# A change to a kernel

A Trainium2 kernel in Tile. Each change is traced through the code before it is run; then its result is given, and at the end why.

## The inputs

From the reference program:

~~~python
D_MODEL = 1024
BATCH = 1
SEQ = 1024
DEPTH = 1
DEC_BATCH = 8
DEC_SEQ = 1
PAST_LEN = 8192
PAGE_SIZE = 128
N_META = 16
D_MIX = D_MODEL
HG_WIDTH = D_MIX // 2
HG_HEAD_DIM = 128
HG_HEADS = HG_WIDTH // HG_HEAD_DIM
HG_CHUNK = 64
SSM_WIDTH = D_MIX - HG_WIDTH
SSM_HEAD_DIM = 64
SSM_HEADS = SSM_WIDTH // SSM_HEAD_DIM
SSM_GROUPS = 2
SSM_STATE = 128
SSM_CHUNK = 128
CONV_WIDTH = 4
CONV_DIM = SSM_WIDTH + 2 * SSM_GROUPS * SSM_STATE
D_FF = 2816
D_IN_PROJ = 4 * HG_WIDTH + SSM_WIDTH + CONV_DIM + SSM_HEADS
SPLITS = (HG_WIDTH, 2 * HG_WIDTH, 3 * HG_WIDTH, 4 * HG_WIDTH,
          4 * HG_WIDTH + SSM_WIDTH, 4 * HG_WIDTH + SSM_WIDTH + CONV_DIM)
EPS = 1e-6
kernel_name = 'hymba_hgrn2_mamba2_macaron_step'
_drawn_inputs = setup_inputs
def setup_inputs(seed: int = 0) -> dict:
    key = jax.random.key(seed)
    ks = jax.random.split(key, 32)
    f32 = jnp.float32
    def nrm(k, shape, scale):
        return scale * jax.random.normal(k, shape, f32)
    L = DEPTH
    dt0 = jnp.exp(jax.random.uniform(ks[20], (L, SSM_HEADS), f32, math.log(1e-3), math.log(1e-1)))
    return {
        'x_prompt': nrm(ks[0], (BATCH, SEQ, D_MODEL), 1.0),
        'x_sample': nrm(ks[1], (DEC_BATCH, DEC_SEQ, D_MODEL), 1.0),
        'state_hgrn': nrm(ks[2], (L, DEC_BATCH, HG_HEADS, HG_HEAD_DIM, HG_HEAD_DIM), 0.3),
        'state_ssm': nrm(ks[3], (L, DEC_BATCH, SSM_HEADS, SSM_HEAD_DIM, SSM_STATE), 0.1),
        'state_conv': nrm(ks[4], (L, DEC_BATCH, CONV_WIDTH - 1, CONV_DIM), 1.0),
        'meta_tokens': nrm(ks[5], (N_META, D_MODEL), 1.0),
        'lb_logits': nrm(ks[6], (L + 1, HG_WIDTH), 0.5),
        'norm_ffn1': 1.0 + nrm(ks[7], (L, D_MODEL), 0.02),
        'w_ffn1_gate': nrm(ks[8], (L, D_MODEL, D_FF), D_MODEL ** -0.5),
        'w_ffn1_up': nrm(ks[9], (L, D_MODEL, D_FF), D_MODEL ** -0.5),
        'w_ffn1_down': nrm(ks[10], (L, D_FF, D_MODEL), D_FF ** -0.5),
        'norm_mix': 1.0 + nrm(ks[11], (L, D_MODEL), 0.02),
        'w_in': nrm(ks[12], (L, D_MODEL, D_IN_PROJ), D_MODEL ** -0.5),
        'hg_norm': 1.0 + nrm(ks[13], (L, HG_WIDTH), 0.02),
        'conv_w': nrm(ks[14], (L, CONV_WIDTH, CONV_DIM), CONV_WIDTH ** -0.5),
        'conv_b': nrm(ks[15], (L, CONV_DIM), 0.01),
        'dt_bias': dt0 + jnp.log(-jnp.expm1(-dt0)),
        'a_log': jnp.log(jax.random.uniform(ks[21], (L, SSM_HEADS), f32, 1.0, 16.0)),
        'd_skip': 1.0 + nrm(ks[16], (L, SSM_HEADS), 0.1),
        'ssm_norm': 1.0 + nrm(ks[17], (L, SSM_WIDTH), 0.02),
        'w_out': nrm(ks[18], (L, D_MIX, D_MODEL), D_MIX ** -0.5),
        'norm_ffn2': 1.0 + nrm(ks[19], (L, D_MODEL), 0.02),
        'w_ffn2_gate': nrm(ks[22], (L, D_MODEL, D_FF), D_MODEL ** -0.5),
        'w_ffn2_up': nrm(ks[23], (L, D_MODEL, D_FF), D_MODEL ** -0.5),
        'w_ffn2_down': nrm(ks[24], (L, D_FF, D_MODEL), D_FF ** -0.5),
        'norm_final': 1.0 + nrm(ks[25], (D_MODEL,), 0.02),
    }
def setup_inputs(seed=0):
    import zlib
    import numpy as np
    out = dict(_drawn_inputs(seed))
    spreads = {}
    factors = {'norm_ffn1': 4.262,
     'hg_norm': 8.0,
     'conv_b': 4.043,
     'ssm_norm': 5.452,
     'norm_ffn2': 8.0,
     'norm_final': 2.804}
    for name, (base, spread) in spreads.items():
        noise = np.random.default_rng([zlib.crc32(name.encode()), seed]).standard_normal(out[name].shape)
        drawn = base * np.exp(spread * noise) if base else spread * noise
        out[name] = __import__('jax').numpy.asarray(drawn.astype(out[name].dtype))
    for name, factor in factors.items():
        out[name] = (out[name] * factor).astype(out[name].dtype)
    return out
~~~

## The kernel

This version passes the check below. Parts that the changes do not touch are left out, as marked.

~~~python
import math
from contextlib import ExitStack
import concourse.bass as bass
import concourse.tile as tile
from concourse import mybir
from concourse.masks import make_identity
from concourse._compat import with_exitstack
F32 = mybir.dt.float32
F32R = mybir.dt.float32r
U8 = mybir.dt.uint8
AF = mybir.ActivationFunctionType
ALU = mybir.AluOpType
PSUM = bass.MemoryType.PSUM
DRAM = bass.MemoryType.DRAM
P = 128
D = 1024
KT = D // P
NM = 16
SEQ = 1024
TP = NM + SEQ
NS = 8
T = TP + NS
DFF = 2816
EPS = 1e-6
CHUNKS = [(0, 350), (350, 350), (700, 348)]
CW = 350
SW = 1056
NH = 4
SLOTS = {"x": 16, "u": 12, "s": 8}
NC = 9
CT = [(128 * c, 128) for c in range(8)] + [(1024, 16)]
LEVELS = [1, 2, 4, 8, 16, 32, 64]
C_Q, C_F, C_I, C_G, C_Z, C_X, C_DT = 0, 512, 1024, 1536, 2048, 2560, 3584
class Pack:
    def __init__(self, K, tag="s"):
        self.K = K
        self.tag = tag
        self.left = 0
    def tile(self, shape, dt=F32):
        n = 1
        for s in shape[1:]:
            n *= s
        if n > self.left:
            self.cur = self.K.slot(self.tag)
            self.left = SW
        t = self.cur[: shape[0], SW - self.left : SW - self.left + n]
        self.left -= n
        if len(shape) == 3:
            t = t.rearrange("p (a b) -> p a b", a=shape[1])
        elif len(shape) == 4:
            t = t.rearrange("p (a b c) -> p a b c", a=shape[1], b=shape[2])
        return t
class Core:
    def __init__(self, ctx, tc):
# ... lines 55 to 57 left out
        self.const = ent(tc.tile_pool(name="const", bufs=1))
        self.wraw = ent(tc.tile_pool(name="wraw", bufs=3))
        self.wsp = ent(tc.tile_pool(name="wsp", bufs=3))
        self.tmp = ent(tc.tile_pool(name="tmp", bufs=2))
        self.sml = ent(tc.tile_pool(name="sml", bufs=2))
        self.acc = ent(tc.tile_pool(name="acc", bufs=4, space=PSUM))
        self.mis = ent(tc.tile_pool(name="mis", bufs=4, space=PSUM))
        self.dram = ent(tc.tile_pool(name="dr", bufs=1, space=DRAM))
        self.big = ent(tc.tile_pool(name="big", bufs=1))
        self.n = 0
    def uid(self, s):
        self.n += 1
        return f"{s}_{self.n}"
    def slot(self, tag, w=SW, dt=F32):
        t = self.big.tile([P, SW], dt, tag=tag, name=self.uid(tag), bufs=SLOTS[tag])
        return t[:, :w]
    def t(self, w=CW, tag="t", bufs=7):
        t = self.tmp.tile([P, CW], F32, tag=tag, name=self.uid(tag), bufs=bufs)
        return t[:, :w]
    def psum(self):
        return self.acc.tile([P, 512], F32, tag="acc", name=self.uid("acc"))
    def psm(self):
        return self.mis.tile([P, 512], F32, tag="mis", name=self.uid("mis"))
    def pack(self, tag="s"):
        return Pack(self, tag)
    def weights(self, ap):
        nk, nc_ = ap.shape[1], ap.shape[2]
        raw = self.wraw.tile([P, 1024], F32, tag="raw", name=self.uid("raw"))
        src = raw.rearrange("p (k c) -> p k c", k=nk)
        self.nc.sync.dma_start(src, ap)
        hi = self.wsp.tile([P, 1024], F32R, tag="whi", name=self.uid("whi"))
        lo = self.wsp.tile([P, 1024], F32R, tag="wlo", name=self.uid("wlo"))
        hv = hi[:, : nk * nc_].rearrange("p (k c) -> p k c", k=nk)
        lv = lo[:, : nk * nc_].rearrange("p (k c) -> p k c", k=nk)
        self.nc.scalar.copy(hv, src)
        self.nc.vector.tensor_sub(lv, src, hv.bitcast(F32))
        return hv, lv
    def mm3(self, ps, whi, wlo, xhi, xlo, first, last):
        mm = self.nc.tensor.matmul
        mm(ps, whi, xhi, start=first, stop=False)
        mm(ps, whi, xlo, start=False, stop=False)
        mm(ps, wlo, xhi, start=False, stop=last)
    def rstd(self, out, ps, w):
        nc = self.nc
        r = self.t(w)
        q = self.t(w)
        nc.scalar.activation(q, ps, AF.Ln, bias=self.eps)
        nc.scalar.activation(r, q, AF.Exp, scale=-0.5, bias=self.lna)
        nc.vector.scalar_tensor_tensor(q, r, -1.0, r, ALU.mult, ALU.mult)
        nc.vector.scalar_tensor_tensor(q, ps, EPS, q, ALU.add, ALU.mult)
        nc.vector.scalar_tensor_tensor(out, q, 3.0 * 2.0 ** (-2.0 / 3.0), r, ALU.add, ALU.mult)
def norm_square(K, h, k, c, sq):
    c0, w = CHUNKS[c]
    nc = K.nc
    hs = h[k][:, c0 : c0 + w]
    if k == 0:
        nc.scalar.activation(sq[:, :w], hs, AF.Square)
    else:
        t = K.t(w)
        nc.scalar.activation(t, hs, AF.Square)
        nc.gpsimd.tensor_add(sq[:, :w], sq[:, :w], t)
def norm_finish(K, h, c, sq, wcol):
    c0, w = CHUNKS[c]
    cs = slice(c0, c0 + w)
    nc = K.nc
    ps = K.psm()
    nc.tensor.matmul(ps[:, :w], K.ones[D], sq[:, :w], start=True, stop=True)
    r = K.t(w)
    K.rstd(r, ps[:, :w], w)
    for k in range(KT):
        xn = K.t(w)
        nc.vector.scalar_tensor_tensor(xn, h[k][:, cs], wcol[:, k : k + 1], r, ALU.mult, ALU.mult)
        nc.scalar.copy(K.xhi[k][:, cs], xn)
        nc.vector.tensor_sub(K.xlo[k][:, cs], xn, K.xhi[k][:, cs].bitcast(F32))
def new_x(K):
    K.xhi, K.xlo = [], []
    for k in range(KT):
        K.xhi.append(K.slot("x", dt=F32R))
        K.xlo.append(K.slot("x", dt=F32R))
def new_sq(K):
    return [K.t(tag="sq", bufs=3) for c in range(3)]
def proj(K, wh, wl, evac, chunks=(0, 1, 2)):
    for c in chunks:
        c0, w = CHUNKS[c]
        ps = K.psum()[: wh.shape[2], :w]
        for k in range(KT):
            K.mm3(ps, wh[:, k], wl[:, k], K.xhi[k][:, c0 : c0 + w], K.xlo[k][:, c0 : c0 + w], k == 0, k == KT - 1)
        evac(c0, w, ps)
def proj_first(K, units):
    for c in (0, 1):
        for wh, wl, evac in units:
            proj(K, wh, wl, evac, (c,))
    for wh, wl, evac in units:
        proj(K, wh, wl, evac, (2,))
def ffn(K, h, wg, wu, wd, after):
    nc = K.nc
    NG = DFF // 256
    wgv = wg.rearrange("(k p) c -> p k c", p=P)
    wuv = wu.rearrange("(k p) c -> p k c", p=P)
    wdv = wd.rearrange("(g j p) c -> g p j c", p=P, j=2)
    def gateup(g):
        hh, hl = [], []
        for j in range(2):
            hh.append(K.slot("u", dt=F32R))
            hl.append(K.slot("u", dt=F32R))
        for j in range(2):
            fs = slice((2 * g + j) * P, (2 * g + j + 1) * P)
            ss = {}
            def ev_g(c0, w, ps):
                ss[c0] = K.t(w)
                nc.scalar.activation(ss[c0], ps, AF.Silu)
            def ev_u(c0, w, ps):
                hd = ss[c0]
                nc.vector.tensor_mul(hd, ps, hd)
                hiv = hh[j][:, c0 : c0 + w]
                nc.scalar.copy(hiv, hd)
                nc.vector.tensor_sub(hl[j][:, c0 : c0 + w], hd, hiv.bitcast(F32))
            units = [(*K.weights(wgv[:, :, fs]), ev_g), (*K.weights(wuv[:, :, fs]), ev_u)]
            if g == 0 and j == 0:
                proj_first(K, units)
            else:
                for un in units:
                    proj(K, *un)
        return hh, hl
    def down(g, hh, hl, last):
        sp = [K.weights(wdv[g, :, :, q * 512 : (q + 1) * 512]) for q in range(2)]
        def one(o, c):
            c0, w = CHUNKS[c]
            dh, dl = sp[o // 4]
            f = (o % 4) * P
            ps = K.psum()
            for j in range(2):
                K.mm3(ps[:, :w], dh[:, j, f : f + P], dl[:, j, f : f + P], hh[j][:, c0 : c0 + w], hl[j][:, c0 : c0 + w], j == 0, j == 1)
            hs = h[o][:, c0 : c0 + w]
            nc.vector.scalar_tensor_tensor(hs, ps[:, :w], 0.5, hs, ALU.mult, ALU.add)
        if not last:
            for o in range(KT):
                for c in range(3):
                    one(o, c)
        else:
            for c in range(3):
                for o in range(KT):
                    one(o, c)
                    after(o, c)
    prev = None
    for g in range(NG):
        cur = gateup(g)
        if prev is not None:
            down(g - 1, *prev, False)
        prev = cur
    down(NG - 1, *prev, True)
def constants(K, a):
    nc = K.nc
    cst = K.const
    K.ident = cst.tile([P, P], F32, name="ident")
    make_identity(nc, K.ident)
    K.ones = {}
    for n in (1, P, 256, D):
        K.ones[n] = cst.tile([P, P], F32, name=f"ones{n}")
        nc.vector.memset(K.ones[n], 1.0 / n)
    K.eps = cst.tile([P, 1], F32, name="eps")
    nc.vector.memset(K.eps, EPS)
    K.lna = cst.tile([P, 1], F32, name="lna")
    nc.vector.memset(K.lna, -math.log(2.0) / 3.0)
    rows = {"norm_ffn1": 8, "norm_mix": 8, "norm_ffn2": 8, "conv_w": 32, "conv_b": 8, "hg_norm": 4, "ssm_norm": 4, "lb_logits": 8}
    off = {}
    n = 0
    prm = K.t(P)
    for name, r in rows.items():
        off[name] = (n, r)
        nc.sync.dma_start(prm[n : n + r, :], a[name].rearrange("l (k p) -> (l k) p" if len(a[name].shape) == 2 else "l j (k p) -> (l j k) p", p=P))
        n += r
    ps = K.psm()
    nc.tensor.transpose(ps[:, :n], prm[:n, :], K.ident[:n, :n])
    K.col = cst.tile([P, n], F32, name="col")
    nc.vector.tensor_copy(K.col, ps[:, :n])
    K.pc = {name: K.col[:, o : o + r] for name, (o, r) in off.items()}
def constants_mix(K, a):
    nc = K.nc
    cst = K.const
    K.tri = cst.tile([P, P], F32, name="tri")
    nc.gpsimd.affine_select(K.tri, K.ones[1], pattern=[[1, P]], compare_op=ALU.is_ge, fill=0.0, base=0, channel_multiplier=-1)
    K.mid = cst.tile([P, P], U8, name="mid")
    nc.gpsimd.tensor_copy(K.mid, K.ident)
    K.mask = {}
    for m in LEVELS:
        nb = 64 // m
        f = K.sml.tile([P, 64], F32, tag="mf", name=K.uid("mf"))
        fv = f.rearrange("p (b i) -> p b i", i=m)
        on = K.ones[1][:, :64].rearrange("p (b i) -> p b i", i=m)
        nc.gpsimd.affine_select(fv, on, pattern=[[-2 * m, nb], [0, m]], compare_op=ALU.is_ge, fill=0.0, base=0, channel_multiplier=1)
        nc.gpsimd.affine_select(fv, fv, pattern=[[2 * m, nb], [0, m]], compare_op=ALU.is_ge, fill=0.0, base=m - 1, channel_multiplier=-1)
        u = cst.tile([P, 64], U8, name=f"mask{m}")
        nc.gpsimd.tensor_copy(u, f)
        K.mask[m] = u
    l0, l1 = K.pc["lb_logits"][:, 0:4], K.pc["lb_logits"][:, 4:8]
    e = K.sml.tile([P, 12], F32, tag="lbe", name="lbe", bufs=1)
# ... lines 255 to 258 left out
    nc.vector.tensor_add(e[:, 8:12], e[:, 0:4], e[:, 4:8])
    nc.vector.reciprocal(e[:, 8:12], e[:, 8:12])
    K.lb = cst.tile([P, 4], F32, name="lb")
    K.oml = cst.tile([P, 4], F32, name="oml")
    nc.vector.tensor_mul(K.lb, e[:, 0:4], e[:, 8:12])
    nc.vector.tensor_scalar(K.oml, K.lb, -1.0, 1.0, ALU.mult, ALU.add)
    K.dtb = cst.tile([P, 8], F32, name="dtb")
    nc.gpsimd.dma_start(K.dtb, a["dt_bias"].to_broadcast([P, 8]))
    K.an = cst.tile([P, 8], F32, name="an")
    nc.gpsimd.dma_start(K.an, a["a_log"].to_broadcast([P, 8]))
    nc.scalar.activation(K.an, K.an, AF.Exp)
    nc.vector.tensor_scalar_mul(K.an, K.an, -1.0)
    K.dcol = cst.tile([P, 4], F32, name="dcol")
    for hf in range(2):
        nc.gpsimd.dma_start(K.dcol[64 * hf : 64 * hf + 64, :], a["d_skip"].rearrange("l (j f) -> f l j", f=2)[hf].to_broadcast([64, 4]))
    K.sel16 = cst.tile([16, 8], F32, name="sel16")
    s2 = K.sml.tile([16, 8], F32, tag="s2", name="s2", bufs=1)
    nc.gpsimd.affine_select(K.sel16, K.ones[1][:16, :8], pattern=[[-1, 8]], compare_op=ALU.is_equal, fill=0.0, base=0, channel_multiplier=1)
    nc.gpsimd.affine_select(s2, K.ones[1][:16, :8], pattern=[[-1, 8]], compare_op=ALU.is_equal, fill=0.0, base=-8, channel_multiplier=1)
    nc.gpsimd.tensor_add(K.sel16, K.sel16, s2)
def load_input(K, a, h, sqs):
    nc = K.nc
    toks = [(0, 16, a["meta_tokens"])]
    for i in range(8):
        toks.append((16 + 128 * i, 128, a["x_prompt"][0, 128 * i : 128 * (i + 1), :]))
    toks.append((TP, NS, a["x_sample"].rearrange("b s d -> (b s) d")))
    done = 0
    for i, (t0, n, src) in enumerate(toks):
        xt = K.slot("u", w=D)
        (nc.scalar if i % 2 else nc.sync).dma_start(xt[:n], src)
        for q in range(2):
            ps = K.psm()
            for k in range(4):
                nc.tensor.transpose(ps[:, k * P : k * P + n], xt[:n, (4 * q + k) * P : (4 * q + k + 1) * P], K.ident[:n, :n])
            for k in range(4):
                if k % 2:
                    nc.scalar.copy(h[4 * q + k][:, t0 : t0 + n], ps[:, k * P : k * P + n])
                else:
                    nc.vector.tensor_copy(h[4 * q + k][:, t0 : t0 + n], ps[:, k * P : k * P + n])
        while done < 3 and sum(CHUNKS[done]) <= t0 + n:
            for k in range(KT):
                norm_square(K, h, k, done, sqs[done])
            norm_finish(K, h, done, sqs[done], K.pc["norm_ffn1"])
            done += 1
def ssm_project(K, a, o):
    nc = K.nc
    wv = a["w_in"][0].rearrange("(k p) c -> p k c", p=P)
    pc = K.pc
    rw = K.sml.tile([P, KT, 8], F32, tag="rdt", name="rdt", bufs=1)
    nc.gpsimd.dma_start(rw, wv[:, :, C_DT : C_DT + 8])
    wd = K.sml.tile([P, KT, 16], F32R, tag="wdt", name="wdt", bufs=1)
    nc.scalar.copy(wd[:, :, 0:8], rw)
    nc.vector.tensor_sub(wd[:, :, 8:16], rw, wd[:, :, 0:8].bitcast(F32))
    dtT = K.slot("u", w=T)[:16]
    def proj_dt(c):
        c0, w = CHUNKS[c]
        ps = K.psum()
        for k in range(KT):
            nc.tensor.matmul(ps[:16, :w], wd[:, k], K.xhi[k][:, c0 : c0 + w], start=k == 0, stop=False)
            nc.tensor.matmul(ps[:16, :w], wd[:, k], K.xlo[k][:, c0 : c0 + w], start=False, stop=k == KT - 1)
        nc.scalar.copy(dtT[:, c0 : c0 + w], ps[:16, :w])
    sc = K.slot("u", w=D)[:24]
    nc.sync.dma_start(sc, a["state_conv"].rearrange("l b j c -> (l b j) c"))
    ps = K.psm()
    for k in range(8):
        nc.tensor.transpose(ps[:, 24 * k : 24 * k + 24], sc[:, k * P : (k + 1) * P], K.ident[:24, :24])
    K.st = K.pack()
    sb = K.st.tile([P, 8, 8, 3])
    nc.vector.tensor_copy(sb.rearrange("p k b j -> p (k b j)"), ps[:, :192])
    nc.sync.dma_start(o["conv_sample"][0, :, 0:2, :], a["state_conv"][0, :, 1:3, :])
    K.xs = []
    def unit(k):
        rt = K.slot("u", w=T + 3)
        nc.gpsimd.memset(rt[:, 0:3], 0.0)
        left = [3]
        def ev(c0, w, ps):
            nc.scalar.copy(rt[:, 3 + c0 : 3 + c0 + w], ps)
            left[0] -= 1
            if left[0] == 0:
                conv(k, rt)
        return (*K.weights(wv[:, :, C_X + k * P : C_X + (k + 1) * P]), ev)
    def conv(k, rt):
# ... lines 341 to 351 left out
        pr = K.psm()
        nc.tensor.transpose(pr[:11, :P], rt[:, TP : TP + 11], K.ident)
        cr = K.sml.tile([16, P], F32, tag="cr", name=K.uid("cr"))
# ... lines 355 to 359 left out
        for un in first:
            proj(K, *un, (c,))
        proj_dt(c)
    for un in first:
# ... lines 364 to 368 left out
def ssm_decay(K, dtT):
    nc = K.nc
    ps = K.psm()
    for c, (t0, n) in enumerate(CT):
        nc.tensor.matmul(ps[:n, 8 * c : 8 * c + 8], dtT[:, t0 : t0 + n], K.sel16, start=True, stop=True)
    nc.tensor.matmul(ps[:8, 72:80], dtT[:, TP:T], K.sel16, start=True, stop=True)
    st = K.st
    def small(name):
        return st.tile([P, 80])
    K.dt = small("dt")
# ... lines 379 to 401 left out
    K.da = da
# ... lines 403 to 407 left out
    K.cum = small("cum")
# ... lines 409 to 411 left out
    last = small("last")
    nc.vector.tensor_copy(last[:, 0:72], pc_[:, 128:200])
    K.wdec = small("wdec")
# ... lines 415 to 418 left out
    K.ecl = small("ecl")
# ... lines 420 to 422 left out
    ct = st.tile([72, P])
    nc.vector.tensor_copy(ct, pt[:72, :P])
    K.cumd = K.dram.tile([72, P], F32, name="cumd")
    nc.sync.dma_start(K.cumd, ct)
def ssm_scan(K, a, o):
    nc = K.nc
    st = K.st
    hts = K.pack()
    hbuf = [hts.tile([P, 512]) for _ in range(2)]
    xs, B, C = K.xs[0:4], K.xs[4:6], K.xs[6:8]
    hT = None
    for c, (t0, n) in enumerate(CT):
# ... lines 435 to 438 left out
        ec, bt, cbm = tk.tile([P, 4, P]), tk.tile([P, 256]), tk.tile([P, 2, P])
        cs = slice(t0, t0 + n)
# ... lines 441 to 459 left out
        for hh in range(8):
# ... lines 461 to 464 left out
        py = K.psm()
        for hh in range(8):
# ... lines 467 to 479 left out
        ps = K.psm()
# ... lines 481 to 496 left out
    expd = ex.tile([8, 4, P])
    o8 = ex.tile([8, 512])
    nc.gpsimd.memset(o8, 1.0)
    nc.gpsimd.affine_select(expd.rearrange("h j (f p) -> h j f p", f=2), o8.rearrange("h (j f p) -> h j f p", j=4, f=2), pattern=[[-2, 4], [-1, 2], [0, 64]], compare_op=ALU.is_equal, fill=0.0, base=0, channel_multiplier=1)
    st = K.pack()
# ... lines 502 to 504 left out
    dT = st.tile([8, 16])
# ... lines 506 to 510 left out
    dec = st.tile([P, 4, 8])
    dx = st.tile([P, 4, 8])
    ys = st.tile([P, 4, 8])
# ... lines 514 to 516 left out
    pr = K.psm()
    for i in range(4):
        nc.tensor.transpose(pr[:8, i * P : (i + 1) * P], (B + C)[i][:, TP:T], K.ident)
    br = st.tile([8, 512])
    nc.scalar.copy(br, pr[:8])
    bd = K.dram.tile([8, 512], F32, name="sbd")
# ... lines 523 to 528 left out
        rows = s[:, 512:1024].rearrange("p (i n) -> p i n", i=4)
        nc.sync.dma_start(sb, sv[0, b])
        nc.sync.dma_start(s[:, 512:1024], bd[b : b + 1, :].to_broadcast([P, 512]))
        jk = K.t(P)
# ... lines 533 to 537 left out
    for j in range(4):
        nc.vector.scalar_tensor_tensor(xs[j][:, TP:T], xs[j][:, TP:T], K.dcol[:, j : j + 1], ys[:, j], ALU.mult, ALU.add)
    K.y = xs
def ssm_gate(K, a):
    nc = K.nc
    wv = a["w_in"][0].rearrange("(k p) c -> p k c", p=P)
    for g in range(2):
        ca = C_Z + 2 * g * P
        for i in range(2):
            y = K.y[2 * g + i]
            def ev(c0, w, ps):
                t = K.t(w)
                nc.scalar.activation(t, ps, AF.Silu)
                nc.vector.tensor_mul(y[:, c0 : c0 + w], y[:, c0 : c0 + w], t)
            proj(K, *K.weights(wv[:, :, ca + i * P : ca + (i + 1) * P]), ev)
        ya, yb = K.y[2 * g], K.y[2 * g + 1]
        for c0, w in CHUNKS:
            cs = slice(c0, c0 + w)
            s0, s1 = K.t(w), K.t(w)
            nc.scalar.activation(s0, ya[:, cs], AF.Square)
            nc.scalar.activation(s1, yb[:, cs], AF.Square)
            nc.vector.tensor_add(s0, s0, s1)
            ps = K.psm()[:, :w]
            nc.tensor.matmul(ps, K.ones[256], s0, start=True, stop=True)
            r = K.t(w)
            K.rstd(r, ps, w)
            for i in range(2):
                y = K.y[2 * g + i]
                nc.vector.scalar_tensor_tensor(y[:, cs], y[:, cs], K.pc["ssm_norm"][:, 2 * g + i : 2 * g + i + 1], r, ALU.mult, ALU.mult)
def hgrn_project(K, a, hd, which):
    nc = K.nc
    wv = a["w_in"][0].rearrange("(k p) c -> p k c", p=P)
    cols = {"q": C_Q, "f": C_F, "v": C_I, "g": C_G}
    lb, oml = K.lb[:, hd : hd + 1], K.oml[:, hd : hd + 1]
    out = {}
    def ev_q(c0, w, ps):
        nc.scalar.activation(out["q"][:, c0 : c0 + w], ps, AF.Silu)
    def ev_f(c0, w, ps):
        f, k = out["f"][:, c0 : c0 + w], out["k"][:, c0 : c0 + w]
        nc.scalar.activation(f, ps, AF.Sigmoid)
        nc.scalar.activation(k, ps, AF.Sigmoid, scale=-1.0)
        nc.vector.tensor_scalar(f, f, oml, lb, ALU.mult, ALU.add)
        nc.vector.tensor_scalar(k, k, oml, None, ALU.mult)
    def ev_v(c0, w, ps):
        nc.scalar.copy(out["v"][:, c0 : c0 + w], ps)
    def ev_g(c0, w, ps):
        nc.scalar.activation(out["g"][:, c0 : c0 + w], ps, AF.Silu)
# ... lines 585 to 591 left out
def hgrn_scan(K, a, o, hd, u):
    nc = K.nc
    q, f, kg, v = u["q"], u["f"], u["k"], u["v"]
    def small(tag, r, w=P):
        return K.sml.tile([r, w], F32, tag=tag, name=K.uid(tag), bufs=1)
# ... lines 597 to 600 left out
        ps = K.psm()
# ... lines 602 to 605 left out
    ps = K.psm()
# ... lines 607 to 610 left out
    vd = K.dram.tile([8, P], F32, name=K.uid("vd"))
    nc.sync.dma_start(vd, vs8)
    qs = small("qs", P, 24)
    for i, src in enumerate((q, f, kg)):
# ... lines 615 to 622 left out
    pv = pp.rearrange("p (c t) -> p c t", c=8)
    s8 = K.psm()
    for half in range(2):
        ps = K.psm()
# ... lines 627 to 633 left out
    for li, m in enumerate(LEVELS):
        nb = 64 // m
        w = TP if m < 16 else 1024
        ps = K.psm()
# ... lines 638 to 652 left out
        fn = fp.tile([P, n])
# ... lines 654 to 660 left out
        ps = K.psm()
# ... lines 662 to 665 left out
    ps = K.psm()
# ... lines 667 to 672 left out
        cc = range(4 * part, min(4 * part + 4, NC))
# ... lines 674 to 699 left out
    for b0 in (0, 4):
        dec = K.slot("s")
        sb = dec[:, 0:512].rearrange("p (b v) -> p b v", b=4)
        vb = dec[:, 512:1024].rearrange("p (b v) -> p b v", b=4)
        nc.sync.dma_start(sb, a["state_hgrn"][0, b0 : b0 + 4, hd].rearrange("b k v -> k b v"))
        nc.sync.dma_start(vb, vd[b0 : b0 + 4].partition_broadcast(P))
        for i in range(4):
            b = b0 + i
            nc.scalar.activation(sb[:, i], sb[:, i], AF.Copy, scale=qs[:, 8 + b : 9 + b])
            nc.vector.scalar_tensor_tensor(sb[:, i], vb[:, i], qs[:, 16 + b : 17 + b], sb[:, i], ALU.mult, ALU.add)
            nc.tensor.matmul(po8[:, 16 + b : 17 + b], sb[:, i], qs[:, b : b + 1], start=True, stop=True)
        nc.sync.dma_start(o["hgrn_sample"][0, b0 : b0 + 4, hd].rearrange("b k v -> k b v"), sb)
    pieces.append((po8, 1024, 24))
    return pieces
def hgrn_out(K, hd, pieces, g):
    nc = K.nc
    for ps, c0, w in pieces:
        cs = slice(c0, c0 + w)
        sq = K.pack()
        s2, r = sq.tile([P, 512]), sq.tile([P, 512])
        nc.scalar.activation(s2[:, :w], ps[:, :w], AF.Square)
        pr = K.psm()
        nc.tensor.matmul(pr[:, :w], K.ones[P], s2[:, :w], start=True, stop=True)
        for b0 in range(0, w, 256):
            bs = slice(b0, min(b0 + 256, w))
            K.rstd(r[:, bs], pr[:, bs], bs.stop - b0)
        nc.vector.scalar_tensor_tensor(r[:, :w], ps[:, :w], K.pc["hg_norm"][:, hd : hd + 1], r[:, :w], ALU.mult, ALU.mult)
        nc.vector.tensor_mul(g[:, cs], r[:, :w], g[:, cs])
def out_operand(K, src, tag):
    nc = K.nc
    hi, lo = K.slot(tag, T, F32R), K.slot(tag, T, F32R)
    nc.scalar.copy(hi, src)
    nc.vector.tensor_sub(lo, src, hi.bitcast(F32))
    return hi, lo
def out_proj(K, a, h, half, ops, after):
    nc = K.nc
    wv = a["w_out"][0].rearrange("(s k p) c -> s p k c", p=P, s=2)[half]
    for cc in range(2):
        for q in range(2):
            f0 = cc * 512 + q * 256
            wh, wl = K.weights(wv[:, :, f0 : f0 + 256])
            for oo in range(2):
                ot = 4 * cc + 2 * q + oo
                for c, (c0, w) in enumerate(CHUNKS):
                    cs = slice(c0, c0 + w)
                    ps = K.psum()
                    for k in range(4):
                        hi, lo = ops[k]
                        K.mm3(ps[:, :w], wh[:, k, oo * P : (oo + 1) * P], wl[:, k, oo * P : (oo + 1) * P], hi[:, cs], lo[:, cs], k == 0, k == 3)
                    nc.vector.tensor_add(h[ot][:, cs], h[ot][:, cs], ps[:, :w])
                    if after is not None:
                        after(ot, c)
def final(K, a, o, h, nf, i):
    nc = K.nc
    t0, n = (16 + 128 * i, 128) if i < 8 else (TP, NS)
    pss = []
    ssq = K.sml.tile([P, 4], F32, tag="ssq", name=K.uid("ssq"))
    for q in range(2):
        ps = K.psm()
        for k in range(4):
            nc.tensor.transpose(ps[:n, k * P : (k + 1) * P], h[4 * q + k][:, t0 : t0 + n], K.ident)
        jk = K.slot("u", w=512)
        nc.scalar.activation(jk[:n], ps[:n], AF.Square, accum_out=ssq[:n, q : q + 1])
        pss.append(ps)
    nc.vector.tensor_add(ssq[:n, 0:1], ssq[:n, 0:1], ssq[:n, 1:2])
    nc.vector.tensor_scalar(ssq[:n, 0:1], ssq[:n, 0:1], 1.0 / D, EPS, ALU.mult, ALU.add)
    nc.scalar.activation(ssq[:n, 1:2], ssq[:n, 0:1], AF.Sqrt)
    nc.vector.reciprocal(ssq[:n, 1:2], ssq[:n, 1:2])
    nc.vector.tensor_mul(ssq[:n, 2:3], ssq[:n, 1:2], ssq[:n, 1:2])
    nc.vector.tensor_mul(ssq[:n, 2:3], ssq[:n, 2:3], ssq[:n, 0:1])
    nc.vector.tensor_scalar(ssq[:n, 2:3], ssq[:n, 2:3], -0.5, 1.5, ALU.mult, ALU.add)
    nc.vector.tensor_mul(ssq[:n, 1:2], ssq[:n, 1:2], ssq[:n, 2:3])
    yt = K.slot("u", w=D)
    for q in range(2):
        qs = slice(512 * q, 512 * q + 512)
        nc.vector.scalar_tensor_tensor(yt[:n, qs], pss[q][:n], ssq[:n, 1:2], nf[:n, qs], ALU.mult, ALU.mult)
    dst = o["y_prompt"][0, 128 * i : 128 * i + 128, :] if i < 8 else o["y_sample"].rearrange("b s d -> (b s) d")
    nc.sync.dma_start(dst, yt[:n])
@with_exitstack
def body(ctx, tc, a, o):
    nc = tc.nc
    K = Core(ctx, tc)
    dbg = o.get("dbg")
    def dump(tiles, w=T):
        for k, t in enumerate(tiles):
            nc.gpsimd.dma_start(dbg[k * P : (k + 1) * P, :w], t[:, :w])
    constants(K, a)
    h = [K.slot("s", w=T) for k in range(KT)]
    new_x(K)
    load_input(K, a, h, new_sq(K))
    hd_ = K.dram.tile([D, T], F32, name="hspill")
    sqs = new_sq(K)
    hx = []
    def after1(k, c):
        norm_square(K, h, k, c, sqs[c])
        if c == 2:
            nc.sync.dma_start(hd_[k * P : (k + 1) * P, :], h[k])
        if k == KT - 1:
            if c == 0:
                new_x(K)
            norm_finish(K, h, c, sqs[c], K.pc["norm_mix"])
    ffn(K, h, a["w_ffn1_gate"][0], a["w_ffn1_up"][0], a["w_ffn1_down"][0], after1)
    if "h1" in o:
        nc.gpsimd.dma_start(o["h1"], hd_)
    constants_mix(K, a)
    md = K.dram.tile([D, T], F32, name="mspill")
    def spill(i, t):
        nc.sync.dma_start(md[i * P : (i + 1) * P, :], t)
    def operand(i, tag):
        t = K.slot("s" if tag == "x" else "u", w=T)
        nc.sync.dma_start(t, md[i * P : (i + 1) * P, :])
        return out_operand(K, t, tag)
    ssm_project(K, a, o)
    ssm_scan(K, a, o)
    for hd in range(NH):
# ... lines 815 to 822 left out
        spill(hd, u["g"])
    if "mix" in o:
        nc.sync.dma_start(o["mix"], md)
    opb = [operand(4 + i, "x") for i in range(4)]
    h = []
    for k in range(KT):
        t = K.slot("s", w=T)
        nc.sync.dma_start(t, hd_[k * P : (k + 1) * P, :])
        h.append(t)
    out_proj(K, a, h, 1, opb, None)
    opa = [operand(i, "u") for i in range(4)]
    sqs2 = new_sq(K)
    def after2(k, c):
        norm_square(K, h, k, c, sqs2[c])
        if k == KT - 1:
            if c == 0:
                new_x(K)
            norm_finish(K, h, c, sqs2[c], K.pc["norm_ffn2"])
    out_proj(K, a, h, 0, opa, after2)
    nf = K.slot("u", w=D)
    nc.sync.dma_start(nf, a["norm_final"][None, :].to_broadcast([P, D]))
    done = [0]
    ends = [16 + 128 * (i + 1) for i in range(8)] + [T]
    def after3(k, c):
        if k == KT - 1:
            while done[0] < 9 and ends[done[0]] <= sum(CHUNKS[c]):
                final(K, a, o, h, nf, done[0])
                done[0] += 1
    ffn(K, h, a["w_ffn2_gate"][0], a["w_ffn2_up"][0], a["w_ffn2_down"][0], after3)
_INS = [
    "x_prompt", "x_sample", "state_hgrn", "state_ssm", "state_conv", "meta_tokens", "lb_logits", "norm_ffn1",
    "w_ffn1_gate", "w_ffn1_up", "w_ffn1_down", "norm_mix", "w_in", "hg_norm", "conv_w", "conv_b", "dt_bias",
    "a_log", "d_skip", "ssm_norm", "w_out", "norm_ffn2", "w_ffn2_gate", "w_ffn2_up", "w_ffn2_down", "norm_final",
]
_OUTS = [
    ("y_prompt", (1, SEQ, D)),
    ("y_sample", (NS, 1, D)),
    ("hgrn_prompt", (1, 1, NH, P, P)),
    ("ssm_prompt", (1, 1, 8, 64, P)),
    ("conv_prompt", (1, 1, 3, D)),
    ("hgrn_sample", (1, NS, NH, P, P)),
    ("ssm_sample", (1, NS, 8, 64, P)),
    ("conv_sample", (1, NS, 3, D)),
]
def kernel(**inputs):
# ... lines 868 to 873 left out
    for name in _INS:
        x = _np.ascontiguousarray(inputs[name])
        arrays[f"in_{name}_dram"] = x
        a[name] = nc.dram_tensor(f"in_{name}_dram", x.shape, mybir.dt.from_np(x.dtype), kind="ExternalInput").ap()
    for i, (name, shape) in enumerate(_OUTS):
        o[name] = nc.dram_tensor(f"out_{i}_dram", shape, F32, kind="ExternalOutput").ap()
# ... lines 880 to 884 left out
~~~

## The check

Each version is built for the chip and then run in the instruction-level simulator with its race detector on. The run must end, and the outputs must be finite and agree with the reference within bounds. A version can fail by a data race, a semaphore race, a deadlock, NaN or inf, wrong values, a read of memory that it has not written, or a refusal by the build. The simulator fills memory that was never written with NaN and refuses most reads of bytes that still belong to an earlier tile. Tile gives a tile its slot at its first write; tiles of one tag take their slots in the order in which the code first writes them, while other ready work may be reordered; a deadlock over slots is found when the kernel is built. The race detector takes semaphore waits and drains, with what follows from them, as order. Queue order serves between TensorE's matmuls and transposes, except in the row-tile case below; on another engine it does not order a compute instruction's write after an earlier compute instruction's read, whatever the distance. It also counts as data races, when nothing orders them, two engines on one PSUM bank and 32-partition quadrant, reads included; two matmuls from different row tiles of one tiling mode into one bank and quadrant; and two Pool instructions in which different Q7 cores both read or both write the same 16 partitions, the cores being counted from each operand's start partition. A wait on an engine's compute instruction covers its earlier compute instructions. Most reads of SBUF or PSUM bytes last written under another tensor's name are refused, padding included.

## Change 1, to the kernel above

~~~diff
--- before.py
+++ after.py
@@ -22,11 +22,11 @@
 T = TP + NS
 DFF = 2816
 EPS = 1e-6
-CHUNKS = [(0, 350), (350, 350), (700, 348)]
-CW = 350
+CHUNKS = [(0, 384), (384, 384), (768, 280)]
+CW = 384
 SW = 1056
 NH = 4
-SLOTS = {"x": 16, "u": 12, "s": 8}
+SLOTS = {"u": 12, "s": 8}
 NC = 9
 CT = [(128 * c, 128) for c in range(8)] + [(1024, 16)]
 LEVELS = [1, 2, 4, 8, 16, 32, 64]
@@ -80,13 +80,16 @@
         return self.mis.tile([P, 512], F32, tag="mis", name=self.uid("mis"))
     def pack(self, tag="s"):
         return Pack(self, tag)
-    def weights(self, ap):
+    def weights(self, ap, tag=None):
         nk, nc_ = ap.shape[1], ap.shape[2]
         raw = self.wraw.tile([P, 1024], F32, tag="raw", name=self.uid("raw"))
         src = raw.rearrange("p (k c) -> p k c", k=nk)
         self.nc.sync.dma_start(src, ap)
-        hi = self.wsp.tile([P, 1024], F32R, tag="whi", name=self.uid("whi"))
-        lo = self.wsp.tile([P, 1024], F32R, tag="wlo", name=self.uid("wlo"))
+        if tag is None:
+            hi = self.wsp.tile([P, 1024], F32R, tag="whi", name=self.uid("whi"))
+            lo = self.wsp.tile([P, 1024], F32R, tag="wlo", name=self.uid("wlo"))
+        else:
+            hi, lo = self.slot(tag, dt=F32R), self.slot(tag, dt=F32R)
         hv = hi[:, : nk * nc_].rearrange("p (k c) -> p k c", k=nk)
         lv = lo[:, : nk * nc_].rearrange("p (k c) -> p k c", k=nk)
         self.nc.scalar.copy(hv, src)
@@ -97,8 +100,13 @@
         mm(ps, whi, xhi, start=first, stop=False)
         mm(ps, whi, xlo, start=False, stop=False)
         mm(ps, wlo, xhi, start=False, stop=last)
-    def rstd(self, out, ps, w):
+    def rstd(self, out, ps, w, after=None):
         nc = self.nc
+        if after is not None:
+            with self.tc.issue_after(after.ins):
+                ld = nc.scalar.preload_act_table_set("natural_log_exp_and_others")
+            with self.tc.issue_after(ld.ins):
+                return self.rstd(out, ps, w)
         r = self.t(w)
         q = self.t(w)
         nc.scalar.activation(q, ps, AF.Ln, bias=self.eps)
@@ -111,29 +119,28 @@
     nc = K.nc
     hs = h[k][:, c0 : c0 + w]
     if k == 0:
-        nc.scalar.activation(sq[:, :w], hs, AF.Square)
-    else:
-        t = K.t(w)
-        nc.scalar.activation(t, hs, AF.Square)
-        nc.gpsimd.tensor_add(sq[:, :w], sq[:, :w], t)
-def norm_finish(K, h, c, sq, wcol):
+        return nc.scalar.activation(sq[:, :w], hs, AF.Square)
+    t = K.t(w)
+    r = nc.scalar.activation(t, hs, AF.Square)
+    nc.gpsimd.tensor_add(sq[:, :w], sq[:, :w], t)
+    return r
+def norm_finish(K, h, c, sq, wcol, after):
     c0, w = CHUNKS[c]
     cs = slice(c0, c0 + w)
     nc = K.nc
     ps = K.psm()
     nc.tensor.matmul(ps[:, :w], K.ones[D], sq[:, :w], start=True, stop=True)
     r = K.t(w)
-    K.rstd(r, ps[:, :w], w)
+    K.rstd(r, ps[:, :w], w, after)
     for k in range(KT):
         xn = K.t(w)
         nc.vector.scalar_tensor_tensor(xn, h[k][:, cs], wcol[:, k : k + 1], r, ALU.mult, ALU.mult)
         nc.scalar.copy(K.xhi[k][:, cs], xn)
         nc.vector.tensor_sub(K.xlo[k][:, cs], xn, K.xhi[k][:, cs].bitcast(F32))
 def new_x(K):
-    K.xhi, K.xlo = [], []
-    for k in range(KT):
-        K.xhi.append(K.slot("x", dt=F32R))
-        K.xlo.append(K.slot("x", dt=F32R))
+    K.xh, K.xl = (K.big.tile([P, KT, T], F32R, tag=n, name=K.uid(n), bufs=1) for n in ("xh", "xl"))
+    K.xhi = [K.xh[:, k] for k in range(KT)]
+    K.xlo = [K.xl[:, k] for k in range(KT)]
 def new_sq(K):
     return [K.t(tag="sq", bufs=3) for c in range(3)]
 def proj(K, wh, wl, evac, chunks=(0, 1, 2)):
@@ -179,18 +186,21 @@
                 for un in units:
                     proj(K, *un)
         return hh, hl
-    def down(g, hh, hl, last):
-        sp = [K.weights(wdv[g, :, :, q * 512 : (q + 1) * 512]) for q in range(2)]
+    def down(gs, hids, chunk_major):
+        sp = [[K.weights(wdv[g, :, :, q * 512 : (q + 1) * 512], "u" if len(gs) == 2 and q == 1 else None) for q in range(2)] for g in gs]
         def one(o, c):
             c0, w = CHUNKS[c]
-            dh, dl = sp[o // 4]
             f = (o % 4) * P
             ps = K.psum()
-            for j in range(2):
-                K.mm3(ps[:, :w], dh[:, j, f : f + P], dl[:, j, f : f + P], hh[j][:, c0 : c0 + w], hl[j][:, c0 : c0 + w], j == 0, j == 1)
+            n = len(gs) * 2
+            for i in range(n):
+                dh, dl = sp[i // 2][o // 4]
+                hh, hl = hids[i // 2]
+                j = i % 2
+                K.mm3(ps[:, :w], dh[:, j, f : f + P], dl[:, j, f : f + P], hh[j][:, c0 : c0 + w], hl[j][:, c0 : c0 + w], i == 0, i == n - 1)
             hs = h[o][:, c0 : c0 + w]
             nc.vector.scalar_tensor_tensor(hs, ps[:, :w], 0.5, hs, ALU.mult, ALU.add)
-        if not last:
+        if not chunk_major:
             for o in range(KT):
                 for c in range(3):
                     one(o, c)
@@ -202,10 +212,11 @@
     prev = None
     for g in range(NG):
         cur = gateup(g)
-        if prev is not None:
-            down(g - 1, *prev, False)
+        if g == NG - 1:
+            down([g - 1, g], [prev, cur], True)
+        elif prev is not None:
+            down([g - 1], [prev], False)
         prev = cur
-    down(NG - 1, *prev, True)
 def constants(K, a):
     nc = K.nc
     cst = K.const
@@ -276,30 +287,58 @@
     nc.gpsimd.affine_select(K.sel16, K.ones[1][:16, :8], pattern=[[-1, 8]], compare_op=ALU.is_equal, fill=0.0, base=0, channel_multiplier=1)
     nc.gpsimd.affine_select(s2, K.ones[1][:16, :8], pattern=[[-1, 8]], compare_op=ALU.is_equal, fill=0.0, base=-8, channel_multiplier=1)
     nc.gpsimd.tensor_add(K.sel16, K.sel16, s2)
-def load_input(K, a, h, sqs):
-    nc = K.nc
-    toks = [(0, 16, a["meta_tokens"])]
-    for i in range(8):
-        toks.append((16 + 128 * i, 128, a["x_prompt"][0, 128 * i : 128 * (i + 1), :]))
-    toks.append((TP, NS, a["x_sample"].rearrange("b s d -> (b s) d")))
-    done = 0
-    for i, (t0, n, src) in enumerate(toks):
+def token_rows(i, meta, prompt, sample):
+    if i == 0:
+        return [(0, NM, meta), (NM, P - NM, prompt[0 : P - NM, :])] if meta is not None else [(NM, P - NM, prompt[0 : P - NM, :])]
+    t0 = P * i - NM
+    if i < 8:
+        return [(0, P, prompt[t0 : t0 + P, :])]
+    return [(0, NM, prompt[t0:SEQ, :]), (NM, NS, sample)]
+def load_input(K, a, h):
+    nc = K.nc
+    meta, prompt, sample = a["meta_tokens"], a["x_prompt"][0], a["x_sample"].rearrange("b s d -> (b s) d")
+    wrow = K.wsp.tile([P, D], F32, tag="wlo", name="wrow")
+    nc.gpsimd.dma_start(wrow, a["norm_ffn1"].to_broadcast([P, D]))
+    tiles = []
+    for i in range(9):
         xt = K.slot("u", w=D)
-        (nc.scalar if i % 2 else nc.sync).dma_start(xt[:n], src)
-        for q in range(2):
+        n = 0
+        for r0, nr, src in token_rows(i, meta, prompt, sample):
+            (nc.scalar if i % 2 else nc.sync).dma_start(xt[r0 : r0 + nr], src)
+            n = r0 + nr
+        tiles.append((xt, n))
+    for i, (xt, n) in enumerate(tiles):
+        ts = slice(P * i, P * i + n)
+        xn = K.slot("u", w=D)
+        st = K.sml.tile([P, 4], F32, tag="st0", name=K.uid("st0"), bufs=3)
+        v, r, q = st[:n, 0:1], st[:n, 1:2], st[:n, 2:3]
+        nc.scalar.activation(xn[:n], xt[:n], AF.Square, accum_out=v)
+        token_rstd(K, v, r, q)
+        nc.vector.scalar_tensor_tensor(xn[:n], xt[:n], r, wrow[:n], ALU.mult, ALU.mult)
+        for b in range(2):
             ps = K.psm()
             for k in range(4):
-                nc.tensor.transpose(ps[:, k * P : k * P + n], xt[:n, (4 * q + k) * P : (4 * q + k + 1) * P], K.ident[:n, :n])
+                nc.tensor.transpose(ps[:, k * P : k * P + n], xn[:n, (4 * b + k) * P : (4 * b + k + 1) * P], K.ident[:n, :n])
+            pv = ps.rearrange("p (k t) -> p k t", k=4)[:, :, :n]
+            hi, lo = K.xh[:, 4 * b : 4 * b + 4, ts], K.xl[:, 4 * b : 4 * b + 4, ts]
+            nc.scalar.copy(hi, pv)
+            nc.vector.tensor_sub(lo, pv, hi.bitcast(F32))
+    for i, (xt, n) in enumerate(tiles):
+        for b in range(2):
+            ps = K.psum()
             for k in range(4):
-                if k % 2:
-                    nc.scalar.copy(h[4 * q + k][:, t0 : t0 + n], ps[:, k * P : k * P + n])
-                else:
-                    nc.vector.tensor_copy(h[4 * q + k][:, t0 : t0 + n], ps[:, k * P : k * P + n])
-        while done < 3 and sum(CHUNKS[done]) <= t0 + n:
-            for k in range(KT):
-                norm_square(K, h, k, done, sqs[done])
-            norm_finish(K, h, done, sqs[done], K.pc["norm_ffn1"])
-            done += 1
+                nc.tensor.transpose(ps[:, k * P : k * P + n], xt[:n, (4 * b + k) * P : (4 * b + k + 1) * P], K.ident[:n, :n])
+            for k in range(4):
+                (nc.scalar.copy if k % 2 else nc.vector.tensor_copy)(h[4 * b + k][:, P * i : P * i + n], ps[:, k * P : k * P + n])
+def token_rstd(K, v, r, q):
+    nc = K.nc
+    nc.vector.tensor_scalar(v, v, 1.0 / D, EPS, ALU.mult, ALU.add)
+    nc.scalar.activation(r, v, AF.Sqrt)
+    nc.vector.reciprocal(r, r)
+    nc.vector.tensor_mul(q, r, r)
+    nc.vector.tensor_mul(q, q, v)
+    nc.vector.tensor_scalar(q, q, -0.5, 1.5, ALU.mult, ALU.add)
+    nc.vector.tensor_mul(r, r, q)
 def ssm_project(K, a, o):
     nc = K.nc
     wv = a["w_in"][0].rearrange("(k p) c -> p k c", p=P)
@@ -555,12 +594,12 @@
             cs = slice(c0, c0 + w)
             s0, s1 = K.t(w), K.t(w)
             nc.scalar.activation(s0, ya[:, cs], AF.Square)
-            nc.scalar.activation(s1, yb[:, cs], AF.Square)
+            an = nc.scalar.activation(s1, yb[:, cs], AF.Square)
             nc.vector.tensor_add(s0, s0, s1)
             ps = K.psm()[:, :w]
             nc.tensor.matmul(ps, K.ones[256], s0, start=True, stop=True)
             r = K.t(w)
-            K.rstd(r, ps, w)
+            K.rstd(r, ps, w, an)
             for i in range(2):
                 y = K.y[2 * g + i]
                 nc.vector.scalar_tensor_tensor(y[:, cs], y[:, cs], K.pc["ssm_norm"][:, 2 * g + i : 2 * g + i + 1], r, ALU.mult, ALU.mult)
@@ -717,64 +756,58 @@
         cs = slice(c0, c0 + w)
         sq = K.pack()
         s2, r = sq.tile([P, 512]), sq.tile([P, 512])
-        nc.scalar.activation(s2[:, :w], ps[:, :w], AF.Square)
+        an = nc.scalar.activation(s2[:, :w], ps[:, :w], AF.Square)
         pr = K.psm()
         nc.tensor.matmul(pr[:, :w], K.ones[P], s2[:, :w], start=True, stop=True)
         for b0 in range(0, w, 256):
             bs = slice(b0, min(b0 + 256, w))
-            K.rstd(r[:, bs], pr[:, bs], bs.stop - b0)
+            K.rstd(r[:, bs], pr[:, bs], bs.stop - b0, an if b0 == 0 else None)
         nc.vector.scalar_tensor_tensor(r[:, :w], ps[:, :w], K.pc["hg_norm"][:, hd : hd + 1], r[:, :w], ALU.mult, ALU.mult)
         nc.vector.tensor_mul(g[:, cs], r[:, :w], g[:, cs])
-def out_operand(K, src, tag):
-    nc = K.nc
-    hi, lo = K.slot(tag, T, F32R), K.slot(tag, T, F32R)
-    nc.scalar.copy(hi, src)
-    nc.vector.tensor_sub(lo, src, hi.bitcast(F32))
-    return hi, lo
 def out_proj(K, a, h, half, ops, after):
     nc = K.nc
     wv = a["w_out"][0].rearrange("(s k p) c -> s p k c", p=P, s=2)[half]
-    for cc in range(2):
-        for q in range(2):
-            f0 = cc * 512 + q * 256
-            wh, wl = K.weights(wv[:, :, f0 : f0 + 256])
-            for oo in range(2):
-                ot = 4 * cc + 2 * q + oo
-                for c, (c0, w) in enumerate(CHUNKS):
-                    cs = slice(c0, c0 + w)
-                    ps = K.psum()
-                    for k in range(4):
-                        hi, lo = ops[k]
-                        K.mm3(ps[:, :w], wh[:, k, oo * P : (oo + 1) * P], wl[:, k, oo * P : (oo + 1) * P], hi[:, cs], lo[:, cs], k == 0, k == 3)
-                    nc.vector.tensor_add(h[ot][:, cs], h[ot][:, cs], ps[:, :w])
-                    if after is not None:
-                        after(ot, c)
+    def one(un, ot, c):
+        wh, wl = un
+        oo = ot % 2
+        c0, w = CHUNKS[c]
+        cs = slice(c0, c0 + w)
+        ps = K.psum()
+        for k in range(4):
+            hi, lo = ops[k]
+            K.mm3(ps[:, :w], wh[:, k, oo * P : (oo + 1) * P], wl[:, k, oo * P : (oo + 1) * P], hi[:, cs], lo[:, cs], k == 0, k == 3)
+        nc.vector.tensor_add(h[ot][:, cs], h[ot][:, cs], ps[:, :w])
+    if after is None:
+        for q in range(4):
+            un = K.weights(wv[:, :, q * 256 : (q + 1) * 256])
+            for ot in (2 * q, 2 * q + 1):
+                for c in range(3):
+                    one(un, ot, c)
+    else:
+        units = [K.weights(wv[:, :, q * 256 : (q + 1) * 256], "u" if q >= 2 else None) for q in range(4)]
+        for c in range(3):
+            for ot in range(KT):
+                one(units[ot // 2], ot, c)
+                after(ot, c)
 def final(K, a, o, h, nf, i):
     nc = K.nc
-    t0, n = (16 + 128 * i, 128) if i < 8 else (TP, NS)
+    t0, n = P * i, min(P, T - P * i)
     pss = []
-    ssq = K.sml.tile([P, 4], F32, tag="ssq", name=K.uid("ssq"))
-    for q in range(2):
+    st = K.sml.tile([P, 4], F32, tag="ssq", name=K.uid("ssq"))
+    yt = K.slot("u", w=D)
+    for b in range(2):
         ps = K.psm()
         for k in range(4):
-            nc.tensor.transpose(ps[:n, k * P : (k + 1) * P], h[4 * q + k][:, t0 : t0 + n], K.ident)
-        jk = K.slot("u", w=512)
-        nc.scalar.activation(jk[:n], ps[:n], AF.Square, accum_out=ssq[:n, q : q + 1])
+            nc.tensor.transpose(ps[:n, k * P : (k + 1) * P], h[4 * b + k][:, t0 : t0 + n], K.ident)
+        nc.scalar.activation(yt[:n, 512 * b : 512 * b + 512], ps[:n], AF.Square, accum_out=st[:n, b : b + 1])
         pss.append(ps)
-    nc.vector.tensor_add(ssq[:n, 0:1], ssq[:n, 0:1], ssq[:n, 1:2])
-    nc.vector.tensor_scalar(ssq[:n, 0:1], ssq[:n, 0:1], 1.0 / D, EPS, ALU.mult, ALU.add)
-    nc.scalar.activation(ssq[:n, 1:2], ssq[:n, 0:1], AF.Sqrt)
-    nc.vector.reciprocal(ssq[:n, 1:2], ssq[:n, 1:2])
-    nc.vector.tensor_mul(ssq[:n, 2:3], ssq[:n, 1:2], ssq[:n, 1:2])
-    nc.vector.tensor_mul(ssq[:n, 2:3], ssq[:n, 2:3], ssq[:n, 0:1])
-    nc.vector.tensor_scalar(ssq[:n, 2:3], ssq[:n, 2:3], -0.5, 1.5, ALU.mult, ALU.add)
-    nc.vector.tensor_mul(ssq[:n, 1:2], ssq[:n, 1:2], ssq[:n, 2:3])
-    yt = K.slot("u", w=D)
-    for q in range(2):
-        qs = slice(512 * q, 512 * q + 512)
-        nc.vector.scalar_tensor_tensor(yt[:n, qs], pss[q][:n], ssq[:n, 1:2], nf[:n, qs], ALU.mult, ALU.mult)
-    dst = o["y_prompt"][0, 128 * i : 128 * i + 128, :] if i < 8 else o["y_sample"].rearrange("b s d -> (b s) d")
-    nc.sync.dma_start(dst, yt[:n])
+    nc.vector.tensor_add(st[:n, 0:1], st[:n, 0:1], st[:n, 1:2])
+    token_rstd(K, st[:n, 0:1], st[:n, 2:3], st[:n, 3:4])
+    for b in range(2):
+        qs = slice(512 * b, 512 * b + 512)
+        nc.vector.scalar_tensor_tensor(yt[:n, qs], pss[b][:n], st[:n, 2:3], nf[:n, qs], ALU.mult, ALU.mult)
+    for r0, nr, dst in token_rows(i, None, o["y_prompt"][0], o["y_sample"].rearrange("b s d -> (b s) d")):
+        nc.sync.dma_start(dst, yt[r0 : r0 + nr])
 @with_exitstack
 def body(ctx, tc, a, o):
     nc = tc.nc
@@ -786,18 +819,18 @@
     constants(K, a)
     h = [K.slot("s", w=T) for k in range(KT)]
     new_x(K)
-    load_input(K, a, h, new_sq(K))
+    load_input(K, a, h)
     hd_ = K.dram.tile([D, T], F32, name="hspill")
     sqs = new_sq(K)
     hx = []
     def after1(k, c):
-        norm_square(K, h, k, c, sqs[c])
+        an = norm_square(K, h, k, c, sqs[c])
         if c == 2:
             nc.sync.dma_start(hd_[k * P : (k + 1) * P, :], h[k])
         if k == KT - 1:
             if c == 0:
                 new_x(K)
-            norm_finish(K, h, c, sqs[c], K.pc["norm_mix"])
+            norm_finish(K, h, c, sqs[c], K.pc["norm_mix"], an)
     ffn(K, h, a["w_ffn1_gate"][0], a["w_ffn1_up"][0], a["w_ffn1_down"][0], after1)
     if "h1" in o:
         nc.gpsimd.dma_start(o["h1"], hd_)
@@ -805,10 +838,12 @@
     md = K.dram.tile([D, T], F32, name="mspill")
     def spill(i, t):
         nc.sync.dma_start(md[i * P : (i + 1) * P, :], t)
-    def operand(i, tag):
-        t = K.slot("s" if tag == "x" else "u", w=T)
+    def operand(i, hi, lo, tag):
+        t = K.slot(tag, w=T)
         nc.sync.dma_start(t, md[i * P : (i + 1) * P, :])
-        return out_operand(K, t, tag)
+        nc.scalar.copy(hi, t)
+        nc.vector.tensor_sub(lo, t, hi.bitcast(F32))
+        return hi, lo
     ssm_project(K, a, o)
     ssm_scan(K, a, o)
     for hd in range(NH):
@@ -823,31 +858,30 @@
         spill(hd, u["g"])
     if "mix" in o:
         nc.sync.dma_start(o["mix"], md)
-    opb = [operand(4 + i, "x") for i in range(4)]
+    new_x(K)
+    opb = [operand(4 + i, K.xhi[i], K.xlo[i], "s") for i in range(4)]
     h = []
     for k in range(KT):
         t = K.slot("s", w=T)
         nc.sync.dma_start(t, hd_[k * P : (k + 1) * P, :])
         h.append(t)
     out_proj(K, a, h, 1, opb, None)
-    opa = [operand(i, "u") for i in range(4)]
+    opa = [operand(i, K.slot("u", T, F32R), K.slot("u", T, F32R), "u") for i in range(4)]
     sqs2 = new_sq(K)
     def after2(k, c):
-        norm_square(K, h, k, c, sqs2[c])
+        an = norm_square(K, h, k, c, sqs2[c])
         if k == KT - 1:
             if c == 0:
                 new_x(K)
-            norm_finish(K, h, c, sqs2[c], K.pc["norm_ffn2"])
+            norm_finish(K, h, c, sqs2[c], K.pc["norm_ffn2"], an)
     out_proj(K, a, h, 0, opa, after2)
     nf = K.slot("u", w=D)
     nc.sync.dma_start(nf, a["norm_final"][None, :].to_broadcast([P, D]))
-    done = [0]
-    ends = [16 + 128 * (i + 1) for i in range(8)] + [T]
+    tiles = [(0, 3), (3, 6), (6, 9)]
     def after3(k, c):
         if k == KT - 1:
-            while done[0] < 9 and ends[done[0]] <= sum(CHUNKS[c]):
-                final(K, a, o, h, nf, done[0])
-                done[0] += 1
+            for i in range(*tiles[c]):
+                final(K, a, o, h, nf, i)
     ffn(K, h, a["w_ffn2_gate"][0], a["w_ffn2_up"][0], a["w_ffn2_down"][0], after3)
 _INS = [
     "x_prompt", "x_sample", "state_hgrn", "state_ssm", "state_conv", "meta_tokens", "lb_logits", "norm_ffn1",
~~~

### Trace

1. The hunks in order, no judgement yet.
- Constants: `CHUNKS` becomes 384/384/280, `CW` becomes 384, and tag `x` leaves `SLOTS`. `u` stays 12 and `s` stays 8.
- `weights`: an optional tag puts hi/lo into `big` slots instead of `whi`/`wlo`.
- `rstd`: an optional `after` adds a table preload on ScalarE between `issue_after` edges.
- `norm_square` returns its Square; `norm_finish` passes it on. `new_x` makes two `[P, 8, T]` tiles, tags `xh`/`xl`, one buffer each.
- `down` takes lists of groups. The last two groups are merged, chunk-major, with q=1 weights in `u`.
- `load_input`: nine 128-token tiles in `u`, token-major norm, transposes through `mis`, then `h` filled through `acc`. `token_rstd` is new.
- `ssm_gate`, `hgrn_out`: pass the Square to `rstd`.
- `out_proj`: chunk-major when `after` is given, q>=2 weights in `u`.
- `final`: 128-aligned tiles; the Square's junk output goes into `yt`.
- `body`: `operand` writes into given tiles; `nf` stays a `u` slot; finals are three per chunk.

2. Chunks. 384+384+280 = 1048 = T. A PSUM chunk is 384·4 = 1536 B, inside a 2 KiB bank. `K.t(w)` has w ≤ 384 = `CW`. These agree.

3. SBUF space. The 16 `x` slots were 16·4224 = 67584 B; `xh`+`xl` are 2·33536 = 67072 B. The ten `tmp` tiles grow from 1408 (padded) to 1536 B, +1280, and `st0` adds 96. Net growth is about 0.9 KiB. `hgrn_scan` small tiles are partly left out, so the total cannot be formed and nothing is built on it.

4. Does `load_input` cover every token? i=0 gives rows 0..16 meta and 16..128 `prompt[0:112]`. i=4 gives t0=496, rows `prompt[496:624]`. i=8 gives t0=1008, rows 0..16 `prompt[1008:1024]` and 16..24 sample, so n=24 and `ts` is 1024..1048. All rows read, `xt[:n]`, are written by the DMAs. Complete.

5. Do `u` slots suffice there? Nine `xt` stay live until the second loop and `xn` takes the other three in turn. `xn3` waits for `xn0`, whose readers are four transposes per b into `mis` tiles evacuated by `nc.scalar.copy(hi, pv)` and `tensor_sub(lo, pv, ...)`. Nothing in that chain needs a fourth slot. `wrow` holds one of three `wlo` buffers until the last product. It closes on the three free slots.

6. Legality and numbers there. `tensor_sub(lo, pv, hi.bitcast(F32))` has one PSUM input and one SBUF input, and the Trainium skill's PSUM page allows one tensor input from PSUM to a VectorE instruction. `token_rstd` gets v = sum of squares, then v/D+EPS, Sqrt, reciprocal and a Newton step r(1.5−0.5r²v). In `final`, v is column 0, r column 2, q column 3, and column 1 is consumed by the add beforehand. The values are sound.

7. `rstd` with `after`. `self.tc` would be set in the part of `__init__` left out. The edges run from a Square traced earlier to a load traced later and on to Ln/Exp traced later still, so they follow trace order and form no cycle.

8. `xh`/`xl` with one buffer. `new_x` in `after1` comes at c=0, k=7. Readers of the old pair are the `gateup` projections, all written before the last `down`. For `opb`, the old pair's readers precede it in code. In `after2`, the old pair's readers are the matmuls of `out_proj` half 1, finished by then in code order. Only `xhi[0..3]` and `xlo[0..3]` are written and read for `opb`. No wait points backwards.

9. `out_proj` half 0, slots of `u`. `opa` holds 4·2 = 8; the staging `t` is freed after its copy and subtraction. Units q=2 and q=3 take 2·2 = 4. The sum is 12, exactly the pool, and `after2` takes no `u`. It fits with none to spare.

10. The merged `down` in ffn1. NG = 2816/256 = 11, so the last trip is g=10. `gateup` takes four `u` slots (hh, hl for j=0,1). At g=9, `down([8], ...)` is written, which frees group 8. At g=10 live hidden tiles are group 9 (4) and group 10 (4). The list `sp` with `"u" if len(gs) == 2 and q == 1` takes hi, lo for g=9 and hi, lo for g=10: four more. 4+4+4 = 12. `after1` takes no `u` slot. q=0 uses two of three `whi`/`wlo`. ffn1 fits exactly.

11. Is ffn2 the same? Before it stand `nf = K.slot("u", w=D)` and its `dma_start(nf, ...)`. `nf` is read in `final` by `nf[:n, qs]`, for tiles 0 to 8, the last three only after chunk c=2. So one `u` slot is held from before ffn2's first hidden tile to the end. Middle trips, g=5: nf 1 + group 4 (4) + group 5 (4) = 9. Fine. Last trip: nf 1 + group 9 (4) + group 10 (4) = 9, and three slots remain for four weight tiles. The first writes in order are g9 q1 hi, g9 q1 lo, g10 q1 hi; the fourth, g10 q1 lo, finds no free slot.

12. Can a release come before that write? The candidates are:
- Group 9 and 10 hidden tiles: `one(o, c)` reads all of them for every o and c, the last at o=7, c=2. One PSUM chain runs i = 0..3 and `sp[i // 2][o // 4]` for o ≥ 4, i=2 reads `dl` of g10 q1, the missing tile. So o=4 at c=0 already cannot complete.
- The three weight tiles placed: read up to o=7, c=2, inside the same chains.
- `nf`: released after `final(8)`, which `after3(7, 2)` reaches only after o=7 at c=2.
Each holder waits for a matmul that needs the missing tile.

13. Could reordering avoid it? The tiles of one tag are first written in code order, so `nf` cannot be put off behind the hidden tiles or weights. `yt` in `final` also takes `u`, but it comes later in that order and only adds to the demand. The earlier version had the last `down` in group 10 alone: nf 1 + group 10 (4), weights in `wsp`, leaving slots over. The change moved four weight tiles and kept four extra hidden tiles in the same 12, and ffn1 without `nf` hides this.

14. Remaining place, `final`: `yt` receives the Square output and then the product, and the rows stored, `yt[r0:r0+nr]`, are all written. No separate fault appears.

15. Weighing. Most places close. The shortage of step 11 is independent of schedule: 13 tiles must be live together in 12 `u` slots, with a closed circle of waits. It would be met when the kernel is built, before any value or race is tested. The forecast is a deadlock over `u` slots in the last `down` of ffn2.

Verdict before the run: it deadlocks (chance of passing: 4 in 100).

### Result

The version deadlocked.

~~~text
DeadlockException: Deadlock detected!
Tile u_2227_18401 (needed by I-18403, InstTensorTensor from kernel.py::96) is waiting for a slot of tag 'u' of pool 'big' (bufs=12); all of that tag's slots are held by u_1571_12604, u_2118_17460, u_2119_17461, u_2120_17462, u_2121_17463, u_2182_18022, u_2183_18023, u_2184_18024, u_2185_18025, u_2220_18388, u_2221_18389, u_2226_18400.
Tile acc_2248_18591 (needed by I-18592, InstMatmult from kernel.py::100) is waiting for a slot of tag 'acc' of pool 'acc' (bufs=4); all of that tag's slots are held by acc_2232_18460, acc_2233_18474, acc_2234_18488, acc_2235_18502.
If the tiles on a line above must be live at the same time, raise bufs= for their tag or give some of them another tag.
  line 914, in kernel: with _tile.TileContext(nc) as tc:
~~~

## Trying a fix

Step 11 found this fault. The held list matches it: u_1571 is `nf`, u_2118 to u_2121 and u_2182 to u_2185 are two hidden groups, u_2220, u_2221 and u_2226 are weights; u_2227 is the thirteenth. A repair must take `nf` out of `u`; `yt` goes too, since twelve remain held until chunk 2.

~~~diff
--- before.py
+++ after.py
@@ -795,5 +795,5 @@
     pss = []
     st = K.sml.tile([P, 4], F32, tag="ssq", name=K.uid("ssq"))
-    yt = K.slot("u", w=D)
+    yt = K.wraw.tile([P, D], F32, tag="raw", name=K.uid("yt"))
     for b in range(2):
         ps = K.psm()
@@ -876,11 +876,13 @@
             norm_finish(K, h, c, sqs2[c], K.pc["norm_ffn2"], an)
     out_proj(K, a, h, 0, opa, after2)
-    nf = K.slot("u", w=D)
-    nc.sync.dma_start(nf, a["norm_final"][None, :].to_broadcast([P, D]))
+    nf = []
     tiles = [(0, 3), (3, 6), (6, 9)]
     def after3(k, c):
         if k == KT - 1:
+            if c == 0:
+                nf.append(K.wraw.tile([P, D], F32, tag="raw", name="nf"))
+                nc.sync.dma_start(nf[0], a["norm_final"][None, :].to_broadcast([P, D]))
             for i in range(*tiles[c]):
-                final(K, a, o, h, nf, i)
+                final(K, a, o, h, nf[0], i)
     ffn(K, h, a["w_ffn2_gate"][0], a["w_ffn2_up"][0], a["w_ffn2_down"][0], after3)
 _INS = [
~~~

The last `down` now needs exactly 12 `u` slots. `nf` and `yt` are first written after the last weight load, when `raw` has no other user: `nf` keeps one of its three buffers and `yt` alternates over two, each freed by its store. Tiles of 1024 float32 match the tag's size, so no space is added. The remaining risk is a value fault or race that the build failure hid in the rest of the change. Chance of passing: 82 in 100.

The patched version passed the check.

The run confirms that the build's slot deadlock is gone and that no race or value fault lay behind it in the simulator; the patched version was not run on a chip. The patch cures the fault for the check and keeps the merged, chunk-major `down`. It gives up the load of `nf` ahead of ffn2 and holds `yt` to two `raw` buffers. The sentence that a repair must take `nf` out of `u` is too strict: another tag for any one of the thirteen tiles, or one more `u` buffer if SBUF has room, would also make the count fit, as the message says. Nor is `yt` part of the circle, since no matmul of `down` reads it or waits for a tile that `final` holds. Moving `nf` alone was not run.

## Why change 1 failed

The rule comes from the check's statement of Tile and from the message: slots of a tag go out in code order of first write, and a request waits until a holder is released. A set of tiles that must be live together therefore has to fit in the tag's `bufs`. Before the change, the last `down` handled group 10 alone and kept its weights in `whi`/`wlo`, so `nf` had room in `u`.

On a chip. The build stops while the instructions are being ordered, so no program exists and nothing reaches a chip.

The trace in hindsight. The forecast was right. Steps 11 and 12 decided it: the count with `nf`, and that no holder could leave. One small number is off: step 3's "Net growth is about 0.9 KiB"; −512 + 1280 + 96 is 864 B, 0.84 KiB. Step 7 rested on `self.tc` from the left-out part of `__init__`. The result also bears out step 10: ffn1 fitted, since the stop falls in ffn2. The patched version keeps the tight sums of steps 9 and 10, the preload edges of step 7 and `load_input`, so those doubts are settled for the simulator.

To carry over. When a change moves tiles into a shared tag or keeps its tiles live longer, count the tiles that must be live together at every caller, including long-held ones such as a norm row written before the loop, against `bufs` at the trip that holds the most, here the last. A second caller of the same function may carry one tile more.
